# A change to a kernel

A Trainium2 kernel in raw Bass. Each change is traced through the code before it is run; then its result is given, and at the end why.

## The inputs

From the reference program:

~~~python
D_MODEL = 1024
BATCH = 1
SEQ = 256
DEPTH = 2
HEAD_DIM = 64
MIX_WIDTH = D_MODEL
MOBA_HEADS = 6
MLSTM_HEADS = 4
SWA_Q_HEADS = 6
SWA_KV_HEADS = 2
MOBA_WIDTH = MOBA_HEADS * HEAD_DIM
MLSTM_WIDTH = MLSTM_HEADS * HEAD_DIM
SWA_Q_WIDTH = SWA_Q_HEADS * HEAD_DIM
SWA_KV_WIDTH = SWA_KV_HEADS * HEAD_DIM
MOBA_BLOCK = 256
MOBA_TOPK = 3
MOBA_Q_CHUNK = 64
MLSTM_CHUNK = 64
CONV_WIDTH = 4
SWA_WINDOW = 128
ROPE_THETA = 10000.0
D_FF = 4 * D_MODEL
NORM_EPS = 1e-6
IN_SPLITS = (MOBA_WIDTH, MOBA_WIDTH, MOBA_WIDTH, SWA_Q_WIDTH, SWA_KV_WIDTH, SWA_KV_WIDTH, 2 * MLSTM_WIDTH, MLSTM_WIDTH, MLSTM_WIDTH, MLSTM_HEADS, MLSTM_HEADS)
IN_WIDTH = sum(IN_SPLITS)
GRID_W = 64
CTX_LEN = 256
N_Q_HEADS = 8
N_KV_HEADS = 2
GQA_GROUP = N_Q_HEADS // N_KV_HEADS
ATTN_WIDTH = N_Q_HEADS * HEAD_DIM
KV_WIDTH = N_KV_HEADS * HEAD_DIM
CONV_GROUPS = 4
CONV_WIDTH_2 = CONV_GROUPS * 64
CONV_K = 3
FOURIER_GROUPS = 4
FOURIER_GROUP_DIM = 64
N_BRANCHES = 3
D_FF_2 = 4 * D_MODEL
Q_BLOCK = 128
def setup_inputs(seed=0):
    out = dict(first_inputs(seed))
    for name, value in second_inputs(seed + 1).items():
        if name != "x":
            out[name + "_2"] = value
    return out
def setup_inputs(seed=0):
    import zlib
    import numpy as np
    out = dict(_drawn_inputs(seed))
    spreads = {}
    factors = {'conv_b': 4.109,
     'igate_b': 41.654,
     'mlstm_norm': 4.577,
     'moba_q_norm': 8.0,
     'moba_k_norm': 8.0,
     'swa_q_norm': 8.0,
     'swa_k_norm': 8.0,
     'swa_sinks': 3.645,
     'ctx_2': 8.0,
     'c_ctx_2': 3.045,
     'b_mod_2': 4.688,
     'g_norm1_2': 4.441,
     'g_norm2_2': 3.526,
     'g_q_2': 8.0,
     'g_k_2': 8.0}
    for name, (base, spread) in spreads.items():
        noise = np.random.default_rng([zlib.crc32(name.encode()), seed]).standard_normal(out[name].shape)
        drawn = base * np.exp(spread * noise) if base else spread * noise
        out[name] = __import__('jax').numpy.asarray(drawn.astype(out[name].dtype))
    for name, factor in factors.items():
        out[name] = (out[name] * factor).astype(out[name].dtype)
    return out
~~~

## The kernel

This version passes the check below. Parts that the changes do not touch are left out, as marked.

~~~python
from contextlib import ExitStack
from itertools import islice
import numpy as np
import concourse.bass as bass
from concourse import mybir
F32 = mybir.dt.float32
F32R = mybir.dt.float32r
ALU = mybir.AluOpType
ACT = mybir.ActivationFunctionType
AX_X = mybir.AxisListType.X
P = 128
D = 1024
KT = D // P
S = 256
NT = S // P
DEPTH = 2
DH = 64
# ... lines 18 to 34 left out
QH, KVH = 8, 2
RAW_N, HL_N = 6, 4
CW = 2048
SPLIT_LEAD = 3
N1 = 12 + 4 + 32
GR1 = 11
UC1 = 18
# ... lines 42 to 47 stand in the diff
class Slot:
    made = 0
    def __init__(self, c, groups, step=1):
        self.c, self.here, self.step, self.n = c, groups > 0, step, 2 * groups
# ... lines 52 to 69 left out
class Pass:
    def __init__(self, p):
        self.p, self.layer, self.stream = p, (0, 0, 1)[p], (1, 0, 0)[p]
# ... lines 73 to 89 left out
        self.mlp = DEPTH + p
        self.qk = p + mini
        self.att = 16 * p
# ... lines 93 to 99 stand in the diff
MT_BANK = (1, 0, 1)
PASSES = []
for _p in range(3):
# ... lines 103 to 110 left out
        self.q, self.stream = q, 1 if mini else q.stream
# ... lines 112 to 115 left out
K_ID, K_ONE, K_TRI = 0, 128, 256
# ... lines 117 to 122 left out
def shape_constants():
# ... lines 124 to 138 left out
    cols = np.tile(np.arange(64, dtype=np.float32)[:, None] * inv2, (S // 64, 1))
# ... lines 140 to 157 left out
def build(nc, a, out):
    with ExitStack() as ctx:
        at = [16512]
        def sb(name, shape, dt=F32, where=None):
            size = 4 * int(np.prod(shape[1:]))
            offset = at[0] if where is None else where
            if where is None:
                at[0] += (size + 31) // 32 * 32
            return nc.alloc_sbuf_tensor_at(name, shape, dt, offset=offset)
        def sem(name):
            return ctx.enter_context(nc.semaphore(name))
        at_raw = at[0]
        RAW = sb("RAW", [P, RAW_N, CW])
        HI = sb("HI", [P, HL_N, CW], F32R)
        LO = sb("LO", [P, RAW_N, CW], F32R, at_raw)
        X = sb("X", [P, NT, D])
        at_ah = at[0]
        AH = sb("AH", [P, KT, S], F32R)
        AL = sb("AL", [P, KT, S], F32R)
        at_yn = at[0]
# ... lines 178 to 184 left out
        PM = sb("PM", [P, 2, 512])
        at_pt = at[0]
        PTS = sb("PTS", [P, 2, 512])
        CT = sb("CT", [P, K_W])
        PAR = sb("PAR", [P, 256])
        MOD = sb("MOD", [P, DEPTH, 48, 2])
# ... lines 191 to 198 left out
        SSQ = sb("SSQ", [P, 2, NT])
# ... lines 200 to 204 left out
        NB = sb("NB", [P, MOBA_H + SWA_H, 2])
        SUM = sb("SUM", [P, MOBA_H + SWA_H, 2])
# ... lines 207 to 217 left out
        NM2 = sb("NM2", [P, QH, 2])
        SM2 = sb("SM2", [P, QH, 2])
        RN2 = sb("RN2", [P, QH, 2])
# ... lines 221 to 237 left out
        SG = sb("SG", [P, 4, S], F32, at_ptm)
        SO = sb("SO", [P, NT, ML_H * DH], F32, at_ptm)
        HIDH = sb("HIDH", [P, 2, 4, S], F32R, at_z)
        HIDL = sb("HIDL", [P, 2, 4, S], F32R, at_z + 8192)
        GA = sb("GA", [P, NT, 3 * D], F32, at_z)
        ZN = sb("ZN", [P, NT, 1024], F32, at_z + 24576)
        M2 = sb("M2", [P, NT, D], F32, at_z + 24576)
# ... lines 245 to 250 stand in the diff
        at[0] = at_scratch
        CTX = sb("CTX", [P, NT, D])
        QK2 = sb("QK2", [P, NT, 12, DH])
        at_qt2 = at[0]
        QT2 = sb("QT2", [P, 4, S])
        KTB = sb("KTB", [P, 2, 2 * S])
        VB = sb("VB", [P, 2 * NT, P])
        GTB = sb("GTB", [P, D], F32, at_qt2)
# ... lines 259 to 264 left out
        IDM = CT[:, K_ID:K_ID + P]
        ONES = CT[:, K_ONE:K_ONE + P]
        TRI = CT[:, K_TRI:K_TRI + P]
        PS = ctx.enter_context(nc.psum_tensor("PS", [P, 8, 512], F32))
# ... lines 269 to 274 left out
        s_used = sem("chunk_used")
        s_gfree = sem("group_evacuated")
        s_ufree = sem("ubank_evacuated")
# ... lines 278 to 344 left out
        s_qc2 = sem("qk2_transposed_copied")
# ... lines 346 to 351 left out
        s_yl = sem("branches_low")
        s_s2 = sem("scores2")
        s_n2 = sem("row_max2")
        s_x2 = sem("exp2_done")
        s_r2 = sem("exp2_sum_inverted")
        s_e2 = sem("probs2_scaled")
        s_ath = sem("attention_high")
        s_atl = sem("attention_low")
        s_t2 = sem("probs2_transposed")
        s_p2 = sem("probs2_copied")
        s_o2 = sem("head2_output")
        s_oe2 = sem("head2_output_copied")
        s_bg = sem("merge_step_done")
        s_mf = sem("merge_bank_free")
# ... lines 366 to 374 left out
        s_gt = sem("gate_rows")
# ... lines 376 to 440 left out
        def scaled_by(e):
            return norm_scale(e.q, 0, e.stream)
# ... lines 443 to 451 stand in the diff
        @block.sync
        def _(sp):
            sp.dma_start(X[:, :, :], a["x"][0].rearrange("(t p) d -> p t d", p=P)).then_inc(s_xin, 16)
            def load(c, src, kt, n):
                if c >= RAW_N:
                    sp.wait_ge(s_used, c - RAW_N + 1 + HL_N)
                if c == 1:
                    sp.wait_ge(s_cst, 16 * N_CONST)
                dst = RAW[:, c % RAW_N, 0:kt * n].rearrange("p (a n) -> p a n", a=kt)
                sp.dma_start(dst, src).then_inc(s_raw[c % RAW_N], 16)
            n_row = [0]
            def rows(dst, src):
                sp.dma_start(dst, src.partition_broadcast(P)).then_inc(s_row, 16)
# ... lines 465 to 515 left out
        def _(act):
            def cast(dst, src):
                return nc.scalar.copy(dst, src)
# ... lines 519 to 555 left out
            def sum_squares(src, free=None, m=NO_SLOT, junk=YN):
                for half in range(2):
# ... lines 558 to 561 left out
                    cols = slice(512 * half, 512 * half + 512)
                    for t in range(NT):
                        out = YN[:, t, cols] if junk is YN else junk[:, 2 * (NT * half + t):2 * (NT * half + t) + 2, :]
                        last = nc.scalar.activation(out, src[:, t, cols], ACT.Square, scale=D ** -0.5,
                                                    accum_out=SSQ[:, half, t:t + 1])
                last.then_inc(s_ss, 1)
            def high(n, scale=None, shift=None, steps=range(4)):
                for s in steps:
                    act.wait_ge(s_tp, n + s - steps[0] + 1)
                    dst = AH[:, 2 * s:2 * s + 2, :].rearrange("p a n -> p (a n)")
# ... lines 572 to 576 left out
                    for j in range(2):
                        last = nc.scalar.activation(out[:, 256 * j:256 * j + 256],
                                                    PS[:, 6 + s % 2, 256 * j:256 * j + 256], ACT.Identity,
                                                    scale=scale(2 * s + j),
# ... lines 581 to 624 left out
            for l in range(DEPTH):
                L = LAYERS[l]
                c0, g0, u0, t0, h0 = L.c_in, GR1 * l, UC1 * l, 3 * l, 12 * l
# ... lines 628 to 683 left out
                def exps(pair):
                    for h in (2 * pair, 2 * pair + 1):
                        act.wait_ge(s_nb, h0 + h + 1)
                        nc.scalar.activation(PM[:, h % 2, 0:128], PM[:, h % 2, 0:128], ACT.Exp, scale=ISC,
                                             bias=NB[:, h, 0:1], accum_out=SUM[:, h, 0:1])
                        nc.scalar.activation(PM[:, h % 2, 128:384], PM[:, h % 2, 128:384], ACT.Exp, scale=ISC,
                                             bias=NB[:, h, 1:2], accum_out=SUM[:, h, 1:2]).then_inc(s_e, 1)
# ... lines 691 to 697 left out
                def rows_kept(j):
                    act.wait_ge(s_used, L.m_o.c + 2 * j + 2 + HL_N)
                    cast(ROWS4[:, j, :], PS[:, 3, :]).then_inc(s_mrow, 1)
# ... lines 701 to 708 left out
                act.wait_ge(s_gfree, g0 + 8)
# ... lines 710 to 716 left out
                act.wait_ge(s_gfree, g0 + 9)
# ... lines 718 to 723 left out
                cast(QK[:, :, NQK + 1, :], QK[:, :, NQK - 2, :]).then_inc(s_qsw, 1)
# ... lines 725 to 737 left out
                nc.scalar.activation(SKE[:, :, :], SKE[:, :, :], ACT.Exp).then_inc(s_sko, 1)
# ... lines 739 to 747 left out
                act.wait_ge(s_used, L.c_o + 2 + 1 + HL_N)
                high(4 * t0 + 8, gain, steps=(0, 1))
                ahead(L.c_o + 3)
                act.wait_ge(s_used, L.c_o + 3 + 1 + HL_N)
# ... lines 752 to 761 stand in the diff
                    last = nc.scalar.activation(dg[:, k, :], IDM, ACT.Identity,
                                                scale=MOD[:, q.layer, M_GT[n] + k, q.stream:q.stream + 1])
                last.then_inc(s_dgb, 1)
            def gate_rows(n, banks, factor):
                act.wait_ge(s_gt, n + 1)
                for j in range(2):
                    last = nc.scalar.activation(GTB[:, 512 * j:512 * j + 512], PS[:, banks[j], :], ACT.Identity,
                                                scale=factor)
                last.then_inc(s_gtc, 1)
# ... lines 771 to 786 left out
            def tile_squares(q, t, R):
                for half in range(2):
                    act.wait_ge(s_mx, 4 * q.p + 2 * t + half + 1)
                    cols = slice(512 * half, 512 * half + 512)
                    last = nc.scalar.activation(YN[:, t, cols], R[:, t, cols], ACT.Square, scale=D ** -0.5,
                                                accum_out=SSQ[:, half, t:t + 1])
# ... lines 793 to 798 stand in the diff
                    copy_group(0, q.c - 1, ZN[:, :, N_K:1024], 256)
                    act.wait_ge(s_gfree, q.g + 2)
                    cast(VB[:, 2:4, :], ZN[:, :, N_V:1024])
# ... lines 802 to 809 left out
                if q.mini:
                    act.wait_ge(s_qk2, q.qk)
                    cast(QK2[:, :, 10, :], QK2[:, :, 9, :])
                    cast(QK2[:, :, 11, :], QK2[:, :, 8, :]).then_inc(s_qw2, 1)
                rows_out(q.m_in, q.mod_banks)
                qt0 = 3 * q.p + (1 if q.mini else 0)
                for k in range(19):
                    ahead(q.ck(k))
                    if MOD_K < k <= MOD_K + q.m_o.n and k % 2:
                        j = (k - MOD_K) // 2 - 1
                        act.wait_ge(s_used, q.m_o.at(2 * j + 1) + 1 + HL_N)
                        cast(ROWS[:, j % 2, :], PS[:, 3, :]).then_inc(s_mrow, 1)
                    if k == 18:
                        act.wait_ge(s_yc, q.p + 1)
                        act.wait_ge(s_fyc, q.p + 1)
                        act.wait_ge(s_used, q.ck(17) + 1 + HL_N)
                        cast(AH[:, 0:2, :], YC[:, :, :])
                        cast(AH[:, 2:4, :], YF[:, :, :]).then_inc(s_yh, 1)
                    if k == 0 and not q.mini:
                        act.wait_ge(s_gfree, q.g + 2)
                    if k < 3:
# ... lines 831 to 837 stand in the diff
                        copy_group(1, q.ck(k), ZN[:, :, N_Q:N_K], 512)
                    if k == 6:
                        copy_group(0, q.ck(k), ZN[:, :, N_K:1024], 256)
                        act.wait_ge(s_gfree, g0 + 3 + 2)
                        nc.scalar.activation(QK2[:, :, 0:10, :].rearrange("p t h d -> p t (h d)"), ZN[:, :, N_Q:N_V],
                                             ACT.Square).then_inc(s_sq2, 1)
                        cast(VB[:, 2 * q.stream:2 * q.stream + 2, :], ZN[:, :, N_V:1024])
                        act.wait_ge(s_fa, q.p + 1)
                        for j in range(2):
                            last = cast(A12[:, j, :, :].rearrange("p a n -> p (a n)"), PS[:, 6 + j, :])
                        last.then_inc(s_fac, 1)
# ... lines 849 to 860 stand in the diff
                        cast(QK2[:, :, 11, :], QK2[:, :, 8, :]).then_inc(s_qw2, 1)
                        for j in range(2):
# ... lines 863 to 896 stand in the diff
                ahead(q.ck(22))
                ahead(q.c_o)
# ... lines 899 to 910 left out
            for half in range(2):
                act.wait_ge(s_gfree, LP.g + GR2 - 1 + half + 2)
                cols = slice(512 * half, 512 * half + 512)
                act.dma_start(out[0].rearrange("(t p) d -> p t d", p=P)[:, :, cols], X[:, :, cols]).then_inc(s_out, 16)
            act.wait_ge(s_out, 32)
        @block.vector
        def _(dve):
# ... lines 918 to 922 left out
            tt, ts, stt = nc.vector.tensor_tensor, nc.vector.tensor_scalar, nc.vector.scalar_tensor_tensor
# ... lines 924 to 934 left out
            def norm(n, m, src):
                dve.wait_ge(s_ss, n + 1)
                stt(MS[:, 0:2], SSQ[:, 0, :], EPS, SSQ[:, 1, :], ALU.add, ALU.add).then_inc(s_ms, 1)
# ... lines 938 to 941 left out
            def low(n, scale=None, shift=None, steps=range(4)):
                for s in steps:
# ... lines 944 to 946 left out
                    dve.wait_ge(s_thi, n + s - steps[0] + 1)
# ... lines 948 to 965 left out
            def add_group(c, half, res=X, gate=None, g=None, var=None):
                dve.wait_ge(s_used, c + 1 + HL_N)
                cols = slice(512 * half, 512 * half + 512)
# ... lines 969 to 1003 left out
            def mlp(q, c, u, m, later=None):
                e = EARLY.get(q)
                for i in range(4):
                    for j in range(8):
# ... lines 1008 to 1018 left out
                        if j < 4:
                            cols = 2 * (j % 2)
# ... lines 1021 to 1041 left out
            for l in range(DEPTH):
                L = LAYERS[l]
# ... lines 1044 to 1218 left out
                tt(SKE[:, :, :], NB[:, 6:12, :], SK[:, l, :].unsqueeze(2).to_broadcast((P, 6, 2)),
                   ALU.add).then_inc(s_ske, 1)
# ... lines 1221 to 1231 left out
                for j in range(4):
                    g = L.m_o.g + j
                    tt(MOD[:, g // 12, 4 * (g % 12):4 * (g % 12) + 4, :],
                       PS[:, 3, 8 * j:8 * j + 8].rearrange("p (c s) -> p c s", s=2),
                       PAR[:, 128 + 48 * (g // 12) + 4 * (g % 12):132 + 48 * (g // 12) + 4 * (g % 12)].unsqueeze(2)
                       .to_broadcast((P, 4, 2)), ALU.add).then_inc(s_modc, 1)
# ... lines 1238 to 1251 left out
            def head_squares(q, n, h1):
# ... lines 1253 to 1256 left out
                ts(MS[:, 0:w], MS[:, 0:w], 1.0 / DH, EPS, ALU.mult, ALU.add).then_inc(s_ms, 1)
            def head_norm(q, m, h1, signal):
# ... lines 1259 to 1265 left out
                        h = QK2[:, :, a1:a2, :]
                        last = tt(h, h, GQ2[:, q.layer:q.layer + 1, i:i + 1, :].to_broadcast((P, NT, a2 - a1, DH)),
                                  ALU.mult)
# ... lines 1269 to 1285 stand in the diff
                        link(last)
            def output_step(q, t, half, R):
                if t == 0:
                    dve.wait_ge(s_bg, 10 * q.p + 8 + half + 1)
                else:
# ... lines 1291 to 1297 stand in the diff
                for b in range(2):
                    part = slice(4 * b, 4 * b + 4), slice(128 * t, 128 * t + 128)
                    dve.wait_ge(s_th, q.tile(0, t, b) + 1)
                    tt(AL[:, part[0], part[1]], PS[:, 6 + b, :].rearrange("p (a n) -> p a n", a=4),
                       AH[:, part[0], part[1]].bitcast(F32), ALU.subtract).then_inc(s_tl, 1)
            def normed_low(q, t, scale, shift):
# ... lines 1304 to 1313 left out
            def tile_norm(q, t, R):
                dve.wait_ge(s_ms2, 2 * q.p + t + 1)
                stt(MS[:, t:t + 1], SSQ[:, 0, t:t + 1], EPS, SSQ[:, 1, t:t + 1], ALU.add, ALU.add).then_inc(s_ms, 1)
                dve.wait_ge(s_rs, q.pow + 2 + t + 1)
# ... lines 1318 to 1323 stand in the diff
                    spare(q.m_in, 0)
                    head_squares(q, q.qk - 1, 8)
                    head_norm(q, q.pow, 8, True)
                    spare(q.m_in, 1)
                    low(q.t, *norm_scale(q, 0, q.stream))
# ... lines 1329 to 1331 left out
                for k in range(19):
# ... lines 1333 to 1341 left out
                    if k == 18:
                        dve.wait_ge(s_yh, q.p + 1)
                        tt(AL[:, 0:2, :], YC[:, :, :], AH[:, 0:2, :].bitcast(F32), ALU.subtract)
                        tt(AL[:, 2:4, :], YF[:, :, :], AH[:, 2:4, :].bitcast(F32), ALU.subtract).then_inc(s_yl, 1)
                    if k == 3:
                        dve.wait_ge(s_ufree, q.u + 3 + 2)
# ... lines 1348 to 1362 left out
                    if k == 8 and q.stream == 0:
                        qk = QK2[:, :, 0:10, :]
# ... lines 1365 to 1368 left out
                        tt(z[:, :, :, 0:32], qk[:, :, :, 32:64], b, ALU.mult)
                        link(tt(z[:, :, :, 32:64], qk[:, :, :, 0:32], b, ALU.mult))
                        q2 = qk.rearrange("p t h (a d) -> p t (h a) d", a=2)
# ... lines 1372 to 1411 stand in the diff
                merged_low(q, 1)
                dve.wait_ge(s_gtc, 2 * q.p + 1)
# ... lines 1414 to 1429 left out
        def _(pe):
# ... lines 1431 to 1433 left out
            nc.tensor.transpose(PS[:, 7, 0:108], PR1[0:108, :], IDM[0:108, 0:108]).then_inc(s_par, 1)
            pe.wait_ge(s_parc, 1)
            def transposes(source, n, src, steps=range(4), m=NO_SLOT, banks=(4, 5), first=0, free=0):
                if m.here:
                    for j in range(3):
                        if free and j != 1:
                            pe.wait_ge(s_gfree, free - (j == 0))
# ... lines 1441 to 1453 left out
            def residual_turned(free, n, steps):
                pe.wait_ge(s_gfree, free)
# ... lines 1456 to 1535 left out
            def half_group(c, pair, h, n=512, ts=None):
                tokens_out(c, 2 * pair, 4, n, AH[:, 4 * h:4 * h + 4, :], AL[:, 4 * h:4 * h + 4, :], h == 0, h == 1,
                           ts, 4 * h)
# ... lines 1539 to 1582 left out
            for l in range(DEPTH):
                L = LAYERS[l]
# ... lines 1585 to 1713 left out
                pe.wait_ge(s_gfree, g0 + 9)
# ... lines 1715 to 1755 left out
                half_group(L.c_o + 1, 0, 1, ts=ts)
                pe.wait_ge(s_oe, 6 * l + 6 + 1)
                pe.wait_ge(s_modc, L.m_o.g + 4)
                half_group(L.c_o + 2, 1, 0)
                residual_turned(g0 + 10, 4 * t0 + 8, (0, 1))
                half_group(L.c_o + 3, 1, 1)
# ... lines 1762 to 1768 stand in the diff
                                                       QK2[:, t, h + 2 * k:h + 2 * k + 2, :].rearrange("p h d -> p (h d)"),
                                                       IDM)
                    last.then_inc(s_qt2, 1)
            def gate_rows(n, banks):
                pe.wait_ge(s_dgb, n + 1)
                dg = DGB if n % 2 else DGA
                for j in range(2):
                    last = mm(PS[:, banks[j], :], ONES, dg[:, 4 * j:4 * j + 4, :].rearrange("p k n -> p (k n)"),
                              start=True, stop=True)
                last.then_inc(s_gt, 1)
            def merge_tile(q, t, n):
                b, half = divmod(n, 2)
                c, kt = q.ck((19, 19, 20, 20, 21, 22)[n]), 2 if b < 2 else 4
                arrived(c)
                hi, lo = slot(c, kt, D if b < 2 else 512)
                step = q.step(t, n)
                if step % 16 >= 4:
                    pe.wait_ge(s_mf, step - 4 + 1)
# ... lines 1787 to 1799 stand in the diff
                last.then_inc(s_used if t and n in (1, 3, 4, 5) else s_bg, 1)
            def output_tile(q, t, half, h):
                c = q.c_o + 2 * half + h
                arrived(c)
                hi, lo = slot(c, 4, 512)
                step = q.step(t, 6 + half)
                if h == 0:
                    pe.wait_ge(s_mf, step - 4 + 1)
                if half == 0:
# ... lines 1809 to 1815 stand in the diff
                if t:
                    last.then_inc(s_used, 1)
                elif h:
                    last.then_inc(s_bg, 1)
            def tile_transposes(q, stage, t, src):
                for b in range(2):
                    if stage or t:
                        pe.wait_ge(s_tl, q.tile(stage, t, b) - 2 + 1)
                    for j in range(4):
                        last = nc.tensor.transpose(PS[:, 6 + b, 128 * j:128 * j + 128],
                                                   src[:, t, 512 * b + 128 * j:512 * b + 128 * j + 128], IDM)
                    last.then_inc(s_tt, 1)
# ... lines 1828 to 1833 stand in the diff
                ts = q.t
                if q.mini:
                    transposes(q.src, q.t, YN, m=q.m_in, banks=q.mod_banks, free=g0 + 2)
                elif q.m_in.here:
                    for j in range(q.m_in.n):
                        pe.wait_ge(s_gfree, g0 + 1 + j // 2)
                        mod_chunk(q.m_in, j, q.mod_banks)
                for k in range(3):
                    pe.wait_ge(s_ufree, q.u + k + 1)
                    features_out(c0 + k, 4 + (q.u + k) % 2, AH, AL, None if k else ts)
                    if k == 0 and q.mini:
                        pe.wait_ge(s_qw2, q.qk)
# ... lines 1846 to 1850 left out
                pe.wait_ge(s_gfree, g0 + 1)
                tokens_out(c0 + 3, 0, KT, 256, AH, AL, True, True)
                pe.wait_ge(s_gfree, g0 + 2)
                for h in range(2):
                    half_group(c0 + 4 + h, 1, h)
                pe.wait_ge(s_gfree, g0 + 3)
                tokens_out(c0 + 6, 0, KT, 256, AH, AL, True, True)
                for f in range(2):
                    for b in range(2):
                        for t in range(NT):
                            tab = CT[:, K_CL + 2 * S * f + S * t:K_CL + 2 * S * f + S * t + S]
                            last = mm(PS[:, 6 + f, 256 * b:256 * b + 256], ZN[:, t, N_F + 128 * b:N_F + 128 * b + 128],
                                      tab, start=t == 0, stop=t == NT - 1)
# ... lines 1864 to 1871 stand in the diff
                        mod_column(j % 2, 3)
                    if k == 7:
# ... lines 1874 to 1877 left out
                                          A12[:, f, b, :], start=f == 0, stop=f == 1)
                        last.then_inc(s_fy, 1)
# ... lines 1880 to 1940 stand in the diff
                tile_transposes(q, 0, 1, M2)
                for h in range(2):
# ... lines 1943 to 1949 left out
                if q.m_mlp.here:
                    pe.wait_ge(s_mf, 16 * q.p + 13)
# ... lines 1952 to 1955 left out
                pe.wait_ge(s_mf, 16 * q.p + 16)
# ... lines 1957 to 1981 left out
~~~

## The check

Each version is built for the chip and then run in the instruction-level simulator with its race detector on. The run must end, and the outputs must be finite and agree with the reference within bounds. A version can fail by a data race, a semaphore race, a deadlock, NaN or inf, wrong values, a read of memory that it has not written, or a refusal by the build. The simulator fills memory that was never written with NaN and refuses most reads of bytes that still belong to an earlier tile.

## Change 1, to the kernel above

~~~diff
--- before.py
+++ after.py
@@ -42,6 +42,8 @@
 SRC1 = 4
 GR2 = 11
 MOD_K = 11
+MERGE_BANK = (0, 1, 3, 4)
+GATE_EVACS = (3, 3, 4, 6, 7, 8)
 UC2 = 19
 N_F, N_Q, N_K, N_V = 0, 256, 768, 896
 M_SH, M_SC, M_GT = (0, 24), (8, 32), (16, 40)
@@ -93,7 +95,7 @@
     def ck(self, k):
         return self.c_in + k + min(max(k - MOD_K, 0), self.m_o.n)
     def step(self, t, n):
-        return 16 * self.p + (6 * t + n if n < 6 else 6 + 2 * t + n)
+        return 16 * self.p + (4 * t + n if n < 4 else 4 + 2 * t + n if n < 6 else 6 + 2 * t + n)
     def tile(self, stage, t, b):
         return 8 * self.p + 4 * stage + 2 * t + b
 QT_BANK = (0, 1, 0, 0, 1, 0)
@@ -245,6 +247,7 @@
         A12 = sb("A12", [P, 2, 2, S], F32, at_yn)
         YT = sb("YT", [P, QH // 2, S], F32, at_yn + 4096)
         UB = sb("UB", [P, 3, 2, S], F32, at_pm)
+        TMB = sb("TMB", [P, 2, 512], F32, at_yn)
         TM = sb("TM", [P, 2, 512], F32, at_pt)
         DGB = sb("DGB", [P, 8, P], F32, at_z)
         at_end = at[0]
@@ -443,9 +446,8 @@
         def norm_scale(q, n, stream):
             return (lambda k: SCL[:, q.layer, n, k, stream:stream + 1],
                     lambda k: MOD[:, q.layer, M_SH[n] + k, stream:stream + 1])
-        UNITS = (0, 4, 6, 8, 10, 12, 14, 16, 20)
-        def units(k):
-            return range(*UNITS[k - 11:k - 9]) if k >= 11 else ()
+        def pair_of(k):
+            return 2 * (k - 11)
         def head_tile(v):
             return 2 * (v // 4) + v % 2, v % 4 // 2
         block = ctx.enter_context(nc.Block())
@@ -752,10 +754,10 @@
                 high(4 * t0 + 10, gain, steps=(2, 3))
                 sum_squares(X, junk=QKT)
                 mlp(l, L.c_mlp, u0 + 2)
-            def keys_out(qk, j, ctx):
+            def keys_out(qk, j, ctx, bank):
                 act.wait_ge(s_qt2, j + 1)
                 cast(KTB[:, :, S * ctx:S * ctx + S],
-                     PS[:, 6, :].rearrange("p (a n) -> p a n", a=2)).then_inc(s_qc2, 1)
+                     PS[:, bank, :].rearrange("p (a n) -> p a n", a=2)).then_inc(s_qc2, 1)
             def gate_diagonals(q, n, dg):
                 act.wait_ge(s_modc, 12 * q.layer + 6 * n + 6)
                 for k in range(8):
@@ -793,6 +795,24 @@
                 last.then_inc(s_ms2, 1)
             for q in PASSES:
                 c0, g0, R = q.c_in, q.g, CTX if q.stream else X
+                n = 256 if q.stream else 512
+                def pair(v0):
+                    for v in (v0, v0 + 1):
+                        h, t = head_tile(v)
+                        act.wait_ge(s_n2, q.att + v + 1)
+                        act.wait_ge(s_t2, q.att + v + 1)
+                        nc.scalar.activation(PM[:, v % 2, 0:n], PS[:, 4 + v % 2, 0:n], ACT.Exp,
+                                             bias=NM2[:, h, t:t + 1], accum_out=SM2[:, h, t:t + 1]).then_inc(s_x2, 1)
+                    for v in (v0, v0 + 1):
+                        h, t = head_tile(v)
+                        act.wait_ge(s_r2, q.att + v + 1)
+                        nc.scalar.activation(PM[:, v % 2, 0:n], PM[:, v % 2, 0:n], ACT.Identity,
+                                             scale=RN2[:, h, t:t + 1]).then_inc(s_e2, 1)
+                    if v0 >= 4 and v0 % 4 == 2:
+                        heads_out2((v0 - 4) // 4)
+                def heads_out2(m):
+                    act.wait_ge(s_o2, 8 * q.p + 2 * m + 2 + 1)
+                    cast(YT[:, m, :], PS[:, 2, 0:S]).then_inc(s_oe2, 1)
                 if q.mini:
                     ahead(q.c - 1)
                     sum_squares(X, q.g - 1 + 2)
@@ -831,7 +851,7 @@
                         act.wait_ge(s_used, q.ck(k) + 1 + HL_N)
                         cast(UB[:, k, :, :].rearrange("p a n -> p (a n)"), PS[:, 4 + (q.u + k) % 2, :]).then_inc(s_ufree, 1)
                     if k == 0 and q.mini:
-                        keys_out(q.qk - 1, 3 * (q.qk - 1), 1)
+                        keys_out(q.qk - 1, 3 * (q.qk - 1), 1, 6)
                     if k == 3:
                         copy_group(0, q.ck(k), ZN[:, :, N_F:N_Q], 256)
                     if k == 5:
@@ -849,12 +869,6 @@
                     if k == 7:
                         act.wait_ge(s_fy, q.p + 1)
                         cast(YF[:, :, :].rearrange("p a n -> p (a n)"), PS[:, 6, :]).then_inc(s_fyc, 1)
-                    if k >= 8 and k % 2 == 0:
-                        j = k // 2 - 4
-                        act.wait_ge(s_used, q.ck(k) + 1 + HL_N)
-                        for t in range(NT):
-                            last = nc.scalar.activation(GA[:, t, 512 * j:512 * j + 512], PS[:, t, :], ACT.Tanh, scale=0.5)
-                        last.then_inc(s_gfree, 1)
                     if k == 10:
                         act.wait_ge(s_qk2, q.qk + 1)
                         cast(QK2[:, :, 10, :], QK2[:, :, 9, :])
@@ -863,34 +877,24 @@
                             act.wait_ge(s_qt2, qt0 + j + 1)
                             cast(QT2[:, 2 * j:2 * j + 2, :].rearrange("p a n -> p (a n)"),
                                  PS[:, 6 + j, :]).then_inc(s_qc2, 1)
-                        keys_out(q.qk, qt0 + 2, q.stream)
-                    n = 256 if q.stream else 512
-                    for v0 in units(k)[::2]:
-                        for v in (v0, v0 + 1):
-                            if v < 16:
-                                h, t = head_tile(v)
-                                act.wait_ge(s_n2, q.att + v + 1)
-                                act.wait_ge(s_t2, q.att + v + 1)
-                                nc.scalar.activation(PM[:, v % 2, 0:n], PS[:, 4 + v % 2, 0:n], ACT.Exp,
-                                                     bias=NM2[:, h, t:t + 1],
-                                                     accum_out=SM2[:, h, t:t + 1]).then_inc(s_x2, 1)
-                        for v in (v0, v0 + 1):
-                            if v < 16:
-                                h, t = head_tile(v)
-                                act.wait_ge(s_r2, q.att + v + 1)
-                                nc.scalar.activation(PM[:, v % 2, 0:n], PM[:, v % 2, 0:n], ACT.Identity,
-                                                     scale=RN2[:, h, t:t + 1]).then_inc(s_e2, 1)
-                        if v0 >= 4 and v0 % 4 == 2:
-                            m = (v0 - 4) // 4
-                            act.wait_ge(s_o2, 8 * q.p + 2 * m + 2 + 1)
-                            cast(YT[:, m, :], PS[:, 2, 0:S]).then_inc(s_oe2, 1)
+                        keys_out(q.qk, qt0 + 2, q.stream, 5)
+                    if k >= 8 and k % 2 == 0:
+                        j = k // 2 - 4
+                        act.wait_ge(s_used, q.ck(k) + 1 + HL_N)
+                        for t in range(NT):
+                            last = nc.scalar.activation(GA[:, t, 512 * j:512 * j + 512],
+                                                        PS[:, t + (2 if k == 10 else 0), :], ACT.Tanh, scale=0.5)
+                        last.then_inc(s_gfree, 1)
+                    if k >= 11:
+                        pair(pair_of(k))
                     if MOD_K <= k < MOD_K + q.m_o.n:
                         ahead(q.m_o.at(k - MOD_K))
                 ahead(q.ck(19))
+                heads_out2(3)
                 act.wait_ge(s_oe2, 4 * q.p + 4 + 1)
                 cast(AH[:, 4:8, :], YT[:, :, :]).then_inc(s_ath, 1)
                 gate_diagonals(q, 0, DGA)
-                gate_rows(2 * q.p, (4, 5), 0.5)
+                gate_rows(2 * q.p, (2, 5), 0.5)
                 ahead(q.ck(20))
                 merged_high(q, 0)
                 ahead(q.ck(21))
@@ -1269,17 +1273,17 @@
                 last.then_inc(s_qk2, 1) if signal else link(last)
             def merge_step(q, t, n):
                 b, half = divmod(n, 2)
-                if t == 0 or n < 1 or n == 2:
-                    dve.wait_ge(s_bg, 10 * q.p + (n if t == 0 else 6 + n // 2) + 1)
+                if t == 0 or n in (0, 2):
+                    dve.wait_ge(s_bg, 10 * q.p + ((n if n < 4 else n + 2) if t == 0 else 4 + n // 2) + 1)
                 else:
                     dve.wait_ge(s_used, q.ck((19, 19, 20, 20, 21, 22)[n]) + 1 + HL_N)
                 cols = slice(512 * half, 512 * half + 512)
                 ga = GA[:, t, D * b + 512 * half:D * b + 512 * half + 512]
-                dst = M2[:, t, cols] if b == 0 else TM[:, n % 2, :]
-                stt(dst, ga, 1.0, PS[:, q.step(t, n) % 4, :], ALU.add, ALU.mult).then_inc(s_mf, 1)
+                dst = M2[:, t, cols] if b == 0 else TMB[:, n % 2, :]
+                stt(dst, ga, 1.0, PS[:, MERGE_BANK[q.step(t, n) % 4], :], ALU.add, ALU.mult).then_inc(s_mf, 1)
                 if b:
                     dve.wait_ge(s_mf, q.step(t, n) + 1)
-                    last = tt(M2[:, t, cols], M2[:, t, cols], TM[:, n % 2, :], ALU.add)
+                    last = tt(M2[:, t, cols], M2[:, t, cols], TMB[:, n % 2, :], ALU.add)
                     if n == 5:
                         last.then_inc(s_m2, 1)
                     else:
@@ -1291,7 +1295,7 @@
                     dve.wait_ge(s_used, q.c_o + 2 * half + 1 + 1 + HL_N)
                 cols = slice(512 * half, 512 * half + 512)
                 n = q.step(t, 6 + half)
-                tt(TM[:, half, :], PS[:, n % 4, :], GTB[:, cols], ALU.mult).then_inc(s_mf, 1)
+                tt(TM[:, half, :], PS[:, MERGE_BANK[n % 4], :], GTB[:, cols], ALU.mult).then_inc(s_mf, 1)
                 dve.wait_ge(s_mf, n + 1)
                 tt(R[:, t, cols], TM[:, half, :], R[:, t, cols], ALU.add).then_inc(s_mx, 1)
             def merged_low(q, t):
@@ -1318,6 +1322,23 @@
                 ts(YN[:, t, :], R[:, t, :], RS[:, t:t + 1], None, ALU.mult).then_inc(s_nt, 1)
             for q in PASSES:
                 c0, g0, R = q.c_in, q.g, CTX if q.stream else X
+                n = 256 if q.stream else 512
+                def pair(v0):
+                    for v in (v0, v0 + 1):
+                        h, t = head_tile(v)
+                        dve.wait_ge(s_s2, q.att + v + 1)
+                        nc.vector.tensor_reduce(NM2[:, h, t:t + 1], PS[:, 4 + v % 2, 0:n], AX_X, ALU.max,
+                                                negate=True).then_inc(s_n2, 1)
+                    for v in (v0, v0 + 1):
+                        h, t = head_tile(v)
+                        dve.wait_ge(s_x2, q.att + v + 1 + 2)
+                        nc.vector.reciprocal(RN2[:, h, t:t + 1], SM2[:, h, t:t + 1]).then_inc(s_r2, 1)
+                        if v >= 2:
+                            turned_out(v - 2)
+                def turned_out(v):
+                    dve.wait_ge(s_t2, q.att + v + 1 + 2)
+                    dve.wait_ge(s_o2, 8 * q.p + v // 2 + 1)
+                    nc.vector.tensor_copy(PTS[:, v % 2, 0:n], PS[:, 6 + v % 2, 0:n]).then_inc(s_p2, 1)
                 if q.mini:
                     ahead(q.c - 1)
                     norm(q.norm, q.pow - 1, R)
@@ -1372,40 +1393,26 @@
                         link(tt(q2, q2, cos.to_broadcast((P, NT, 20, 32)), ALU.mult))
                         tt(qk[:, :, :, 0:32], qk[:, :, :, 0:32], z[:, :, :, 0:32], ALU.subtract)
                         tt(qk[:, :, :, 32:64], qk[:, :, :, 32:64], z[:, :, :, 32:64], ALU.add).then_inc(s_qk2, 1)
-                    n = 256 if q.stream else 512
-                    for v0 in units(k)[::2]:
-                        for v in (v0, v0 + 1):
-                            if v < 16:
-                                h, t = head_tile(v)
-                                dve.wait_ge(s_s2, q.att + v + 1)
-                                nc.vector.tensor_reduce(NM2[:, h, t:t + 1], PS[:, 4 + v % 2, 0:n], AX_X, ALU.max,
-                                                        negate=True).then_inc(s_n2, 1)
-                        for v in (v0, v0 + 1):
-                            if v < 16:
-                                h, t = head_tile(v)
-                                dve.wait_ge(s_x2, q.att + v + 1 + 2)
-                                nc.vector.reciprocal(RN2[:, h, t:t + 1], SM2[:, h, t:t + 1]).then_inc(s_r2, 1)
-                            if 2 <= v < 18:
-                                dve.wait_ge(s_t2, q.att + v - 2 + 1 + 2)
-                                dve.wait_ge(s_o2, 8 * q.p + (v - 2) // 2 + 1)
-                                nc.vector.tensor_copy(PTS[:, v % 2, 0:n], PS[:, 6 + v % 2, 0:n]).then_inc(s_p2, 1)
+                    if k >= 11:
+                        pair(pair_of(k))
                     if MOD_K <= k < MOD_K + q.m_o.n:
                         ahead(q.m_o.at(k - MOD_K))
                 ahead(q.ck(19))
-                merge_step(q, 0, 0)
-                merge_step(q, 0, 1)
+                for v in (14, 15):
+                    turned_out(v)
+                for m in range(4):
+                    merge_step(q, 0, m)
+                merge_step(q, 1, 0)
                 dve.wait_ge(s_ath, q.p + 1)
                 tt(AL[:, 4:8, :], YT[:, :, :], AH[:, 4:8, :].bitcast(F32), ALU.subtract).then_inc(s_atl, 1)
-                for n in range(2, 6):
-                    merge_step(q, 0, n)
-                merge_step(q, 1, 0)
-                merge_step(q, 1, 1)
+                for m in range(1, 4):
+                    merge_step(q, 1, m)
                 ahead(q.ck(20))
-                merge_step(q, 1, 2)
-                merge_step(q, 1, 3)
-                merged_low(q, 0)
+                merge_step(q, 0, 4)
+                merge_step(q, 0, 5)
                 ahead(q.ck(21))
                 merge_step(q, 1, 4)
+                merged_low(q, 0)
                 merge_step(q, 1, 5)
                 ahead(q.ck(22))
                 ahead(q.c_o)
@@ -1762,7 +1769,7 @@
                 mlp(l, L.c_mlp, u0 + 2, NO_SLOT, 4 * t0 + 8, g0 + 11)
             def turn_heads(n, steps):
                 for j, (h, bank) in enumerate(steps):
-                    pe.wait_ge(s_qc2, n + j + (2 if len(steps) == 1 or j == 2 else 1))
+                    pe.wait_ge(s_qc2, n + (2 if len(steps) == 1 else j + 1 if j < 2 else 2))
                     for k in range(2):
                         for t in range(NT):
                             last = nc.tensor.transpose(PS[:, bank, 256 * k + 128 * t:256 * k + 128 * t + 128],
@@ -1787,13 +1794,11 @@
                 elif step % 16 == 0:
                     pe.wait_ge(s_gfree, q.g + 9 + 2)
                 elif step % 16 == 2:
-                    pe.wait_ge(s_oe2, 4 * q.p + 4 + 1)
-                elif step % 16 == 3:
                     pe.wait_ge(s_modc, q.m_o.g + q.m_o.groups)
                 cols = slice(512 * half, 512 * half + 512) if b < 2 else slice(0, 512)
                 for j in range(kt):
                     th, tl = (w[:, 2 * b + j, 128 * t:128 * t + 128] for w in (AH, AL))
-                    o = PS[:, step % 4, :]
+                    o = PS[:, MERGE_BANK[step % 4], :]
                     mm(o, th, hi[:, j, cols], start=j == 0, stop=False)
                     mm(o, th, lo[:, j, cols], start=False, stop=False)
                     last = mm(o, tl, hi[:, j, cols], start=False, stop=j == kt - 1)
@@ -1809,7 +1814,7 @@
                     pe.wait_ge(s_tl, q.tile(0, t, h) + 1)
                 for j in range(4):
                     th, tl = (w[:, 4 * h + j, 128 * t:128 * t + 128] for w in (AH, AL))
-                    o = PS[:, step % 4, :]
+                    o = PS[:, MERGE_BANK[step % 4], :]
                     mm(o, th, hi[:, j, :], start=h == 0 and j == 0, stop=False)
                     mm(o, th, lo[:, j, :], start=False, stop=False)
                     last = mm(o, tl, hi[:, j, :], start=False, stop=h == 1 and j == 3)
@@ -1828,6 +1833,34 @@
             for q in PASSES:
                 c0, g0 = q.c_in, q.g
                 qt0 = 3 * q.p + (1 if q.mini else 0)
+                n = 256 if q.stream else 512
+                def scores2(v0):
+                    for v in (v0, v0 + 1):
+                        pe.wait_ge(s_x2, q.att + v + 1)
+                    for v in (v0, v0 + 1):
+                        h, t = head_tile(v)
+                        r = 64 * (h % 2)
+                        mm(PS[:, 4 + v % 2, 0:n], QT2[r:r + 64, h // 2, 128 * t:128 * t + 128],
+                           KTB[r:r + 64, 0 if h // 4 == h % 2 else 1, 2 * S - n if q.stream else 0:2 * S],
+                           start=True, stop=True).then_inc(s_s2, 1)
+                def turn2(v0):
+                    for v in (v0, v0 + 1):
+                        pe.wait_ge(s_e2, q.att + v + 1)
+                        pe.wait_ge(s_p2, q.att + v + 1)
+                        for j in range(n // 128):
+                            last = nc.tensor.transpose(PS[:, 6 + v % 2, 128 * j:128 * j + 128],
+                                                       PM[:, v % 2, 128 * j:128 * j + 128], IDM)
+                        last.then_inc(s_t2, 1)
+                def values2(v0):
+                    m, t = divmod(v0 // 2, 2)
+                    pe.wait_ge(s_p2, q.att + v0 + 2 + 2)
+                    pe.wait_ge(s_oe2, 4 * q.p + m + 1)
+                    for j in range(n // 128):
+                        for e in range(2):
+                            last = mm(PS[DH * e:DH * e + DH, 2, 128 * t:128 * t + 128],
+                                      VB[:, j + 2 * q.stream, DH * (m // 2):DH * (m // 2) + DH],
+                                      PTS[:, e, 128 * j:128 * j + 128], start=j == 0, stop=j == n // 128 - 1)
+                    last.then_inc(s_o2, 1)
                 if q.mini:
                     pe.wait_ge(s_gfree, g0 - 1 + 1)
                     tokens_out(q.c - 1, 0, KT, 256, AH, AL, True, True, q.t - 4)
@@ -1864,8 +1897,8 @@
                 last.then_inc(s_fa, 1)
                 for k in range(7, 19):
                     if k % 2:
-                        pe.wait_ge(s_gfree, g0 + 3 + (k - 7) // 2 + 2)
-                    half_group(q.ck(k), 0, (k - 7) % 2)
+                        pe.wait_ge(s_gfree, g0 + GATE_EVACS[(k - 7) // 2] + 2)
+                    half_group(q.ck(k), 1 if k in (9, 10) else 0, (k - 7) % 2)
                     if MOD_K < k <= MOD_K + q.m_o.n and k % 2:
                         j = (k - MOD_K) // 2 - 1
                         pe.wait_ge(s_mrow, q.m_o.g + j + 1)
@@ -1880,61 +1913,43 @@
                     if k == 10:
                         pe.wait_ge(s_qw2, q.qk + 1)
                         pe.wait_ge(s_fyc, q.p + 1)
-                        turn_heads(qt0, ((0, 6), (4, 7), (8, 6)))
+                        pe.wait_ge(s_ufree, q.u + 3 + 2)
+                        turn_heads(qt0, ((0, 6), (4, 7), (8, 5)))
+                    if k == 11:
                         pe.wait_ge(s_qc2, qt0 + 3 + 2)
-                    n = 256 if q.stream else 512
-                    for v0 in units(k)[::2]:
-                        if v0 == 18:
-                            pe.wait_ge(s_yl, q.p + 1)
-                            merge_tile(q, 0, 0)
-                            merge_tile(q, 0, 1)
-                        for v in (v0, v0 + 1):
-                            if v < 16:
-                                pe.wait_ge(s_x2, q.att + v + 1)
-                        for v in (v0, v0 + 1):
-                            if v < 16:
-                                h, t = head_tile(v)
-                                r = 64 * (h % 2)
-                                mm(PS[:, 4 + v % 2, 0:n], QT2[r:r + 64, h // 2, 128 * t:128 * t + 128],
-                                   KTB[r:r + 64, 0 if h // 4 == h % 2 else 1, 2 * S - n if q.stream else 0:2 * S],
-                                   start=True, stop=True).then_inc(s_s2, 1)
-                        for v in (v0, v0 + 1):
-                            if 2 <= v < 18:
-                                pe.wait_ge(s_e2, q.att + v - 2 + 1)
-                                pe.wait_ge(s_p2, q.att + v - 2 + 1)
-                                for j in range(n // 128):
-                                    last = nc.tensor.transpose(PS[:, 6 + v % 2, 128 * j:128 * j + 128],
-                                                               PM[:, v % 2, 128 * j:128 * j + 128], IDM)
-                                last.then_inc(s_t2, 1)
+                    if k >= 11:
+                        v0 = pair_of(k)
+                        scores2(v0)
+                        if v0 >= 2:
+                            turn2(v0 - 2)
                         if v0 >= 4:
-                            m, t = divmod((v0 - 4) // 2, 2)
-                            pe.wait_ge(s_p2, q.att + v0 - 4 + 2 + 2)
-                            pe.wait_ge(s_oe2, 4 * q.p + m + 1)
-                            for j in range(n // 128):
-                                for e in range(2):
-                                    last = mm(PS[DH * e:DH * e + DH, 2, 128 * t:128 * t + 128],
-                                              VB[:, j + 2 * q.stream, DH * (m // 2):DH * (m // 2) + DH],
-                                              PTS[:, e, 128 * j:128 * j + 128], start=j == 0, stop=j == n // 128 - 1)
-                            last.then_inc(s_o2, 1)
+                            values2(v0 - 4)
                     if MOD_K <= k < MOD_K + q.m_o.n:
                         j = k - MOD_K
                         if j == 0:
-                            pe.wait_ge(s_gfree, g0 + 2 + 2)
+                            pe.wait_ge(s_gfree, g0 + 5 + 2)
                         elif j % 2 == 0:
                             pe.wait_ge(s_modc, q.m_o.g + j // 2)
                         mod_chunk(q.m_o, j, (3, 3, 3))
-                for n in (2, 3):
-                    merge_tile(q, 0, n)
+                pe.wait_ge(s_yl, q.p + 1)
+                merge_tile(q, 0, 0)
+                merge_tile(q, 0, 1)
+                turn2(14)
+                values2(12)
+                merge_tile(q, 0, 2)
+                merge_tile(q, 0, 3)
+                values2(14)
+                for m in range(4):
+                    merge_tile(q, 1, m)
+                pe.wait_ge(s_oe2, 4 * q.p + 4 + 1)
+                gate_rows(2 * q.p, (2, 5))
                 pe.wait_ge(s_atl, q.p + 1)
-                for n in range(4, 6):
-                    merge_tile(q, 0, n)
-                gate_rows(2 * q.p, (4, 5))
-                for n in range(4):
-                    merge_tile(q, 1, n)
+                for m in (4, 5):
+                    merge_tile(q, 0, m)
+                merge_tile(q, 1, 4)
                 pe.wait_ge(s_m2, 2 * q.p + 1)
                 tile_transposes(q, 0, 0, M2)
-                for n in range(4, 6):
-                    merge_tile(q, 1, n)
+                merge_tile(q, 1, 5)
                 for h in range(2):
                     output_tile(q, 0, 0, h)
                 pe.wait_ge(s_m2, 2 * q.p + 2)
~~~

### Trace

1. Inventory, in diff order.
- Constants `MERGE_BANK`, `GATE_EVACS`. `step` renumbers the merge.
- `TMB` is added at `at_yn`. `units` becomes `pair_of`.
- ACT: `keys_out` takes a bank. `pair` and `heads_out2` are added. The key copy reads bank 5. The gate evacuation moves after the k==10 block and reads banks 2,3 at k=10. `gate_rows` uses (2,5).
- DVE: `merge_step` has new `s_bg` targets, TMB and merge banks. `output_step` has new banks. `pair` and `turned_out` are added, and the tail order changes.
- PE: new `turn_heads` waits, the step-3 wait dropped and step 2 retargeted, `scores2`/`turn2`/`values2`, new gate waits and pairs, a new mod wait, and a new tail order.

2. Numbering. `step`: (0,0..3)=0..3, (1,0..3)=4..7, (0,4),(0,5)=8,9, (1,4),(1,5)=10,11, outputs 12..15. PE issues exactly this order, and DVE calls the same twelve. The PE wait `s_mf >= step-4+1` therefore names the previous user of the bank.

3. `s_bg`. PE increments it for t=0 at n=0..3 (1..4), for (1,0)=5, (1,2)=6, (0,4)=7, (0,5)=8, and twice for outputs (9,10). DVE waits for n+1 when n<4, for 7 and 8 when n=4,5, and for `4+n//2+1` = 5,6 at t=1. `output_step` waits for 9,10. All match. `s_used` rises at (1,1),(1,3),(1,4),(1,5), so chunks 19,20,21,22 stay in order.

4. Gate banks. With two initial counts, the evacuations are k=3:1, k=5:2, k=6:3, k=8:4, k=10:5, k=12:6, k=14:7, k=16:8, k=18:9.
- k=7 needs 3 (banks 0,1). k=9 on banks 2,3 needs 2 and waits 3. k=11 needs evacuation 4. k=13, 15, 17 need 6, 7, 8. `GATE_EVACS` gives these.
- ACT at k=10 reads `t + 2`, which is where `half_group(..., 1, ...)` puts its pair.
- Does the mod chunk hit bank 3 too early? At k=11 it waits `g0 + 5 + 2`, after that evacuation.
- `values2(0)` first writes bank 2 at k=13, behind wait 6.

5. Turned heads. j=0,1 use banks 6,7 and j=2 uses bank 5. The old last wait, n+4, protected bank 6. Bank 5 instead needs the last UB copy, and `pe.wait_ge(s_ufree, q.u + 3 + 2)` supplies it. In the mini pass bank 6 held the earlier keys. The ACT copy of those precedes its YF copy, and `s_fyc` covers it. `scores2(0)` writes banks 4,5 after `s_qc2 >= qt0+5`, so all three copies are out. ACT's late k=10 evacuation cannot close a cycle, because PE needs it only from k=11's mod chunk onward.

6. Pair pipeline, first trips. k=11: PE scores 0,1; DVE max; ACT exp; DVE reciprocal; ACT scaling. k=12: scores 2,3, then `turn2(0)` after `s_e2`. ACT's exp of 2 waits `s_t2 >= 3`, which with two initial counts is transpose 0. DVE `turned_out(0)` follows. k=13: `values2(0)` waits `s_p2 >= 4`, both copies.

7. A middle trip, k=15, v0=8. `turn2(6)` needs `s_p2` through 5, copied in DVE `pair(6)`. `values2(4)` needs `s_oe2` at m=1, given by `heads_out2(0)` at the end of ACT `pair(6)`, which waits for `values2(2)`, issued at k=14. No cycle.

8. Last trip, k=18: scores 14,15, `turn2(12)`, `values2(10)`. DVE copies 12,13. ACT `heads_out2(2)` wants six values groups, 0 to 10. Tail: PE merges steps 0,1, then `turn2(14)`, then `values2(12)` with `s_p2` at 14+2. DVE `turned_out(14)` wants seven groups, satisfied by `values2(12)`, so PTS is free. `values2(14)` wants `s_p2` at 18, and DVE reaches it before any merge step. PE's steps 2,3 need no `s_mf`. No deadlock.

9. Merge bank hand-over. Steps 0,1 (banks 0,1) wait for all nine evacuations. Step 2 (bank 3) waits for the last `s_modc`. Step 3 (bank 4) has no direct wait. Was score 14 read out? `turn2(14)` on PE precedes it and waits `s_e2`, whose instruction follows the exponential through `s_r2` and `s_x2`; the max reduction precedes that exponential. Closed.

10. Gate rows in banks 2,5. Bank 2 is freed by `pe.wait_ge(s_oe2, 4*q.p+4+1)`; bank 5 by the finished exp of 15. Their ACT copy signals `s_gtc`, on which DVE waits before output steps. `s_mf` at 16 then precedes later PE work. GTB overlays QT2, and all scores finished earlier.

11. TMB. DVE step (0,2) can run while PE's `values2(14)` still reads PTS, which TM overlays; TMB avoids that. TMB is 4096 bytes at `at_yn`. A12 occupies the same 4096 bytes, and YT begins at +4096. A12's last printed readers are the k=7 matmuls, which DVE's `s_bg` waits follow. `tile_squares` writes YN only after `s_mx`. DGA's allocation is left out, so its address cannot be compared.

12. M2. Each first multiply signals `s_mf`, the add waits for its own step count, and other adds are linked. Column half 0 sums n=0,2,4 and half 1 sums n=1,3,5, as before. Tile 0 is complete at (0,5), `s_m2` = 2p+1. PE turns it after (1,4), and all tile-0 merge reads of AH and AL precede that. (1,5) reads tile-1 columns only. DVE runs `merged_low(q, 0)` before (1,5), needing only transposes PE has already issued.

13. AH[4:8]. ACT writes it after `heads_out2(3)`, hence after the k=18 matmuls. DVE waits `s_ath` after step (1,0), and PE's `values2(14)` stands before that merge. PE waits `s_atl` before (0,4). `ahead` calls need ck19 to ck22 used in order, each PE increment being reachable. Closed.

14. Names. The closures read `n` when called. Printed loops now use `m`, so `n` stays 256 or 512. Left-out lines might rebind it; nothing printed does. The later MLP bank choices (wait `s_mf` 16p+13) are also left out; step 12 still uses bank 0.

15. Weighing. No fault follows from printed lines. The riskiest new access is merge step 3 into bank 4, closed by `pe.wait_ge(s_e2, ...)` in `turn2(14)`; next is TMB over A12, closed by the `s_bg` wait. The forecast is a pass, with residual doubt about unseen overlays and MLP bank use.

Verdict before the run: it passes the check (chance of passing: 82 in 100).

### Result

The version passed the check. It also gave the right result on a Trainium2 chip.

## Why change 1 passed

A near version failed with a data race:

~~~text
RaceCondition: Single-core race (core 0)
WRITE(TM_119) without proper synchronization with prior op WRITE(PTS_60) which is DVE instruction #639, but this WRITE is only synchronized with DVE instructions through #637.
Prior Instruction I-4272 : DVE TensorCopy wait:S[head2_output]>=8 out=[dt.float32@PTS_60_set:[[1024, 128], [1, 256]]] in=[dt.float32@PS_set+3072:[[4096, 128], [1, 256]]]  update:S[probs2_copied]++1
[cut]
~~~

From that version to this one:

~~~diff
--- before.py
+++ after.py
@@ -248,4 +248,5 @@
         YT = sb("YT", [P, QH // 2, S], F32, at_yn + 4096)
         UB = sb("UB", [P, 3, 2, S], F32, at_pm)
+        TMB = sb("TMB", [P, 2, 512], F32, at_yn)
         TM = sb("TM", [P, 2, 512], F32, at_pt)
         DGB = sb("DGB", [P, 8, P], F32, at_z)
@@ -1279,9 +1280,9 @@
                 cols = slice(512 * half, 512 * half + 512)
                 ga = GA[:, t, D * b + 512 * half:D * b + 512 * half + 512]
-                dst = M2[:, t, cols] if b == 0 else TM[:, n % 2, :]
+                dst = M2[:, t, cols] if b == 0 else TMB[:, n % 2, :]
                 stt(dst, ga, 1.0, PS[:, MERGE_BANK[q.step(t, n) % 4], :], ALU.add, ALU.mult).then_inc(s_mf, 1)
                 if b:
                     dve.wait_ge(s_mf, q.step(t, n) + 1)
-                    last = tt(M2[:, t, cols], M2[:, t, cols], TM[:, n % 2, :], ALU.add)
+                    last = tt(M2[:, t, cols], M2[:, t, cols], TMB[:, n % 2, :], ALU.add)
                     if n == 5:
                         last.then_inc(s_m2, 1)
~~~

The easiest place to break is DVE's first merge product that goes to a temporary, step (0,2). PE issues `merge_tile(q, 0, 2)` and `merge_tile(q, 0, 3)` before `values2(14)`, so DVE's `s_bg` wait for that step covers neither `values2(14)` nor the `s_p2` wait inside it. DVE has just run `turned_out(14)` and `turned_out(15)` into PTS, and TM lies on PTS at `at_pt`.

The near version wrote `TM[:, n % 2, :]` there. Its message names the prior write: a copy waiting `head2_output>=8`, source `PS_set+3072` (bank 6), destination PTS slot 0. That is v=14 of the first pass. The write is likely the (0,2) product; the message gives only TM. DVE was synchronized through #637, and the copy is #639. By the message, program order on DVE does not order two overlapping writes; the code also leaves PE's later read of PTS open.

`TMB = sb("TMB", [P, 2, 512], F32, at_yn)` moves the product onto 4096 bytes that A12 has finished with and YT, at `at_yn + 4096`, does not share. `output_step` still uses TM, but its wait `10 * q.p + 8 + half + 1` is met by PE work issued after `values2(14)`, which had waited for both PTS copies.

The trace in hindsight. The forecast was right. Step 11 decided it: it found that step (0,2) can run beside `values2(14)` and that `TMB` removes the overlap with PTS. It named only PE's read; the message shows DVE's own earlier write of PTS as the unordered access. Step 15 ranked bank 4 first and TMB second, while the near version broke at the temporary. Steps 11 and 14 left DGA's address, rebinding of `n` and the MLP bank use to left-out lines; the pass shows no failure from them in the runs made. Why `output_step` may keep TM was not traced.

To carry over. When a change moves a consumer's work ahead of another engine's last read of a buffer, check every scratch tensor aliased onto that buffer: a wait on a producer issued before that read covers neither the read nor the same engine's own last unsynchronized write.
